# A change to a kernel

A Trainium2 kernel in Tile. Each change is traced through the code before it is run; then its result is given, and at the end why.

## The inputs

From the reference program:

~~~python
D_MODEL = 2048
BATCH = 1
SEQ = 256
DEPTH = 2
GRID_W = 64
HEAD_DIM = 128
NA_HEADS = 4
NA_WIN_ROWS = 8
NA_WIN_COLS = 16
MLA_HEADS = 6
MLA_Q_RANK = 512
MLA_KV_RANK = 256
MLA_NOPE = 128
MLA_ROPE = 64
MLA_V = 128
MLA_Q_BLOCK = 128
ROPE_THETA = 10000.0
SWA_HEADS = 6
SWA_KV_HEADS = 2
SWA_WINDOW = 128
SWA_BLOCK = 128
D_A = NA_HEADS * HEAD_DIM
D_B = MLA_HEADS * MLA_V
D_C = SWA_HEADS * HEAD_DIM
D_MIX = D_A + D_B + D_C
IN_A = 3 * D_A
IN_B = MLA_Q_RANK + MLA_KV_RANK + MLA_ROPE
IN_C = (SWA_HEADS + 2 * SWA_KV_HEADS) * HEAD_DIM
D_IN = IN_A + IN_B + IN_C
D_FF = -(-8 * D_MODEL // (3 * 256)) * 256
DEEPNORM_ALPHA = (2 * DEPTH) ** 0.25
DEEPNORM_BETA = (8 * DEPTH) ** -0.25
LN_EPS = 1e-5
RMS_EPS = 1e-6
NEG_INF = -1e30
kernel_name = "hybrid_parallel_heads_encoder"
_drawn_inputs = setup_inputs
def setup_inputs(seed: int = 0) -> dict:
    key = jax.random.key(seed)
    ks = jax.random.split(key, 20)
    L, D = DEPTH, D_MODEL
    nrm = jax.random.normal
    beta = DEEPNORM_BETA
    col_scale = np.ones((D_IN,), dtype=np.float32)
    col_scale[2 * D_A:3 * D_A] = beta
    v_c0 = IN_A + IN_B + (SWA_HEADS + SWA_KV_HEADS) * HEAD_DIM
    col_scale[v_c0:v_c0 + SWA_KV_HEADS * HEAD_DIM] = beta
    ukv_scale = np.ones((MLA_HEADS, MLA_NOPE + MLA_V), dtype=np.float32)
    ukv_scale[:, MLA_NOPE:] = beta
    ukv_scale = ukv_scale.reshape(-1)
    return {
        "x": nrm(ks[0], (BATCH, SEQ, D), jnp.float32),
        "c": nrm(ks[1], (BATCH, D), jnp.float32),
        "w_ada": nrm(ks[2], (L, D, 6 * D), jnp.float32) * (0.1 * D ** -0.5),
        "b_ada": nrm(ks[3], (L, 6 * D), jnp.float32) * 0.01,
        "w_in": nrm(ks[4], (L, D, D_IN), jnp.float32) * (D ** -0.5) * jnp.asarray(col_scale),
        "na_rpb": nrm(ks[5], (L, NA_HEADS, 2 * NA_WIN_ROWS - 1, 2 * NA_WIN_COLS - 1), jnp.float32) * 0.1,
        "mla_q_norm": 1.0 + 0.02 * nrm(ks[6], (L, MLA_Q_RANK), jnp.float32),
        "mla_kv_norm": 1.0 + 0.02 * nrm(ks[7], (L, MLA_KV_RANK), jnp.float32),
        "mla_w_uq": nrm(ks[8], (L, MLA_Q_RANK, MLA_HEADS * (MLA_NOPE + MLA_ROPE)), jnp.float32) * (MLA_Q_RANK ** -0.5),
        "mla_w_ukv": nrm(ks[9], (L, MLA_KV_RANK, MLA_HEADS * (MLA_NOPE + MLA_V)), jnp.float32) * (MLA_KV_RANK ** -0.5) * jnp.asarray(ukv_scale),
        "swa_sink": nrm(ks[10], (L, SWA_HEADS), jnp.float32) * 0.5,
        "out_norm_g": 1.0 + 0.02 * nrm(ks[11], (L, D_MIX), jnp.float32),
        "w_o": nrm(ks[12], (L, D_MIX, D), jnp.float32) * (D_MIX ** -0.5) * beta,
        "ln1_g": 1.0 + 0.02 * nrm(ks[13], (L, D), jnp.float32),
        "ln1_b": 0.02 * nrm(ks[14], (L, D), jnp.float32),
        "w_gu": nrm(ks[15], (L, D, 2 * D_FF), jnp.float32) * (D ** -0.5),
        "w_down": nrm(ks[16], (L, D_FF, D), jnp.float32) * (D_FF ** -0.5) * beta,
        "ln2_g": 1.0 + 0.02 * nrm(ks[17], (L, D), jnp.float32),
        "ln2_b": 0.02 * nrm(ks[18], (L, D), jnp.float32),
    }
def setup_inputs(seed=0):
    import zlib
    import numpy as np
    out = dict(_drawn_inputs(seed))
    spreads = {}
    factors = {'na_rpb': 3.061,
     'mla_q_norm': 8.0,
     'mla_kv_norm': 6.67,
     'swa_sink': 8.0,
     'out_norm_g': 5.299}
    for name, (base, spread) in spreads.items():
        noise = np.random.default_rng([zlib.crc32(name.encode()), seed]).standard_normal(out[name].shape)
        drawn = base * np.exp(spread * noise) if base else spread * noise
        out[name] = __import__('jax').numpy.asarray(drawn.astype(out[name].dtype))
    for name, factor in factors.items():
        out[name] = (out[name] * factor).astype(out[name].dtype)
    return out
~~~

## The kernel

This version passes the check below.

~~~python
import math
from contextlib import ExitStack
import numpy as np
import concourse.bass as bass
import concourse.tile as tile
from concourse import mybir
from concourse._compat import with_exitstack
F32 = mybir.dt.float32
F32R = mybir.dt.float32r
AF = mybir.ActivationFunctionType
ALU = mybir.AluOpType
AX = mybir.AxisListType
PSUM = bass.MemoryType.PSUM
P = 128
D = 2048
S = 256
L = 2
KT = D // P
GRID_W = 64
WIN_COLS = 16
A_HEADS = 4
B_HEADS = 6
C_HEADS = 6
C_KV = 2
ROPE = 64
D_FF = 5632
NFF = D_FF // P
FFG = 4
GSZ = NFF // FFG
ALPHA = (2 * L) ** 0.25
LN_EPS = 1e-5
RMS_EPS = 1e-6
BIG = 1e30
SC_AC = 128 ** -0.5
SC_B = 192 ** -0.5
NVEC = 96 + 64 + 4 + 2 + 16
HK = KT // 2
HB, KO = 6, 12
KS, NS = 11, 12
EARLY = (22, 20, 21, 16, 17, 18, 19, 14, 15)
def _stream0():
    seq = [(n, k) for k in range(HK) for n in range(8)]
    for j in range(HK):
        seq += [(EARLY[j], k) for k in range(HK)]
        seq += [(n, HK + j) for n in range(4)]
    for n in EARLY[HK:]:
        seq += [(n, k) for k in range(HK)]
    for n in (4, 5, 6, 7) + EARLY:
        seq += [(n, k) for k in range(HK, KT)]
    for n in range(8, 14):
        seq += [(n, k) for k in range(KT)]
    return seq
def _stream_gu0():
    seq = [(n, k) for k in range(KS) for n in range(HB)]
    for n in range(HB, NS):
        seq += [(n, k) for k in range(KS)]
    for n in range(NS):
        seq += [(n, k) for k in range(KS, KT)]
    return seq
def _stream_head():
    return [(n, k) for k in range(KO) for n in range(HB)] + [(n, k) for n in range(HB) for k in range(KO, KT)]
def _pieces(t, seq):
    ns, ks = np.array(seq).T
    b = t.reshape(-1, P, KT, P)[ns, :, ks]
    return b.reshape(-1, KT, P, P).transpose(0, 2, 1, 3).reshape(-1, P, KT * P)
T2K, T1K, RAWB, HIB = 28, 24, 4, 4
DEFER = 8
RATE = ((0.19, 0.135, 0.135), (0.04, 0.05, 0.05))
NPOOL = 4
V_ADA, V_LN1G, V_LN1B, V_LN2G, V_LN2B = 0, 96, 112, 128, 144
V_QN, V_KVN, V_GN = 160, 164, 166
C_ID, C_FOLD, C_CS, C_MASK, C_ONES, C_DIST = 0, 128, 256, 512, 576, 704
NCONST = 1088
SLOPES = [float(np.float32(2.0 ** (-8.0 * (i + 1) / C_HEADS))) for i in range(C_HEADS)]
@with_exitstack
def tile_encoder(ctx: ExitStack, tc: tile.TileContext, xT, cB, w_ada, vecs, rpb, sink, consts,
                 w_in, w_va, w_vc, w_uq, w_ukv, w_o, w_gu, w_dn, out):
    nc = tc.nc
    pe, ve, ac, po, sy = nc.tensor, nc.vector, nc.scalar, nc.gpsimd, nc.sync
    cst = ctx.enter_context(tc.tile_pool(name="cst", bufs=1))
    wp = ctx.enter_context(tc.tile_pool(name="wp", bufs=1))
    sb = ctx.enter_context(tc.tile_pool(name="sb", bufs=1))
    ps = ctx.enter_context(tc.tile_pool(name="ps", bufs=1, space=PSUM))
    def t2k(name):
        return sb.tile([P, 512], F32, tag="t2k", bufs=T2K, name=name)
    def t2kr(name):
        return sb.tile([P, 512], F32R, tag="t2k", bufs=T2K, name=name)
    def t1k(name):
        return sb.tile([P, S], F32, tag="t1k", bufs=T1K, name=name)
    def tmp(name, tag="tmp", bufs=6):
        return sb.tile([P, S], F32, tag=tag, bufs=bufs, name=name)
    def small(name, n=2):
        return sb.tile([P, n], F32, tag="small", bufs=24, name=name)
    def pg(name):
        return ps.tile([P, 512], F32, tag="g", bufs=4, name=name)
    def pa(tag, bufs, name):
        return ps.tile([P, 512], F32, tag=tag, bufs=bufs, name=name)
    cs = cst.tile([P, NCONST], F32, name="cs")
    ident = cs[:, C_ID:C_ID + P]
    fold = cs[:, C_FOLD:C_FOLD + P]
    cossin = cs[:, C_CS:C_CS + S]
    maskc = cs[:, C_MASK:C_MASK + GRID_W]
    ones = cs[:, C_ONES:C_ONES + P]
    dist = cs[:, C_DIST:C_DIST + 384]
    cond = cst.tile([P, D], F32, name="cond")
    crow = wp.tile([P, D], F32, tag="raw", bufs=RAWB, name="crow")
    sy.dma_start(out=crow[:1], in_=cB)
    vec = cst.tile([P, L * NVEC], F32, name="vec")
    sy.dma_start(out=vec, in_=vecs)
    snk = cst.tile([P, L * C_HEADS], F32, name="snk")
    nsnk = cst.tile([P, L * C_HEADS], F32, name="nsnk")
    def late_constants():
        sy.dma_start(out=cs, in_=consts)
        sy.dma_start(out=snk, in_=sink)
        ve.tensor_scalar(out=nsnk, in0=snk, scalar1=-1.0, scalar2=None, op0=ALU.mult)
    one = tmp("one")
    ve.memset(one, 1.0)
    for i in range(0, D, 512):
        cb = pg(f"cond{i}")
        pe.matmul(cb[:], lhsT=one[:1, :P], rhs=crow[:1, i:i + 512], start=True, stop=True)
        ac.activation(out=cond[:, i:i + 512], in_=cb[:], func=AF.Silu)
    xspin = cst.tile([P, 512], F32R, name="xspin")
    ac.activation(out=xspin, in_=cond[:, :512], func=AF.Copy)
    eps_ln = cst.tile([P, 1], F32, name="eps_ln")
    ve.memset(eps_ln, LN_EPS / (ALPHA * ALPHA))
    warm = cst.tile([P, 1], F32, name="warm")
    eps_rms = cst.tile([P, 1], F32, name="eps_rms")
    ve.memset(eps_rms, RMS_EPS)
    ax = cst.tile([P, KT, S], F32, name="ax")
    def vcol(l, c, n=1):
        return vec[:, l * NVEC + c:l * NVEC + c + n]
    mods = {}
    for l in range(L):
        for part in range(6):
            mods[l, part] = cst.tile([P, KT], F32, name=f"mod{l}_{part}")
    gate = [None]
    last_mm = [None]
    ada_pending = ([(0, p, k) for k in range(KT) for p in (1, 0)]
                   + [(0, 2, k) for k in range(KT)]
                   + [(0, p, k) for k in range(KT) for p in (4, 3)]
                   + [(0, 5, k) for k in range(KT)]
                   + [(1, p, k) for p in (1, 0, 2, 4, 3, 5) for k in range(KT)])
    def ada_group(l, part):
        return 1 if l == 0 and part == 1 else 4 if l == 0 else KT
    def ada_finish(l, part, c0, n):
        m = mods[l, part][:, c0:c0 + n]
        if part in (2, 5):
            ve.tensor_scalar(out=m, in0=m, scalar1=1.0, scalar2=1.0 / ALPHA, op0=ALU.add, op1=ALU.mult)
        elif part in (1, 4):
            ac.activation(out=m, in_=m, func=AF.Copy, bias=1.0)
    def ada(n):
        for _ in range(n):
            if not ada_pending:
                return
            l, part, k = ada_pending.pop(0)
            w = wp.tile([P, D], F32, tag="raw", bufs=RAWB, name=f"ada{l}_{part}_{k}")
            sy.dma_start(out=w, in_=w_ada[l, part * KT + k])
            with after(gate[0]), tc.high_priority(100 if l == 0 and part < 2 else -1000):
                ve.tensor_tensor_reduce(out=w, in0=w, in1=cond, op0=ALU.mult, op1=ALU.add, scale=1.0,
                                        scalar=vcol(l, V_ADA + part * KT + k), accum_out=mods[l, part][:, k:k + 1])
            g = ada_group(l, part)
            if k % g == g - 1:
                ada_finish(l, part, k + 1 - g, g)
    credit = [0.0, 0.0]
    def need(l, part, k=KT - 1):
        g = ada_group(l, part)
        k += g - 1 - k % g
        while (l, part, k) in ada_pending:
            ada(1)
    def pace(us):
        credit[0] += credit[1] * us
        while credit[0] >= 1.0:
            credit[0] -= 1.0
            ada(1)
    uid = [0]
    def raw_ins(i):
        return i.ins if hasattr(i, "ins") else i
    def after(*ins):
        st = ExitStack()
        for i in ins:
            if i is not None:
                st.enter_context(tc.issue_after(i))
        return st
    def wload(src, cols, splits, gates=(), lo_eng=None):
        uid[0] += 1
        u = uid[0]
        pace(5.2 * cols / 2048)
        raw = wp.tile([P, 2048], F32, tag="raw", bufs=RAWB, name=f"raw{u}")
        sy.dma_start(out=raw[:, :cols], in_=src)
        res = []
        c0 = 0
        for i, n in enumerate(splits):
            hi = wp.tile([P, 1024], F32R, tag="hi", bufs=HIB, name=f"hi{u}_{i}")
            lo = wp.tile([P, 1024], F32R, tag="lo", bufs=HIB, name=f"lo{u}_{i}")
            eng = lo_eng[i] if lo_eng else ve
            with after(*gates):
                ac.activation(out=hi[:, :n], in_=raw[:, c0:c0 + n], func=AF.Copy)
                eng.tensor_tensor(out=lo[:, :n], in0=raw[:, c0:c0 + n], in1=hi[:, :n].bitcast(F32), op=ALU.subtract)
            res.append((c0, n, hi, lo))
            c0 += n
        def get(c, n):
            for s0, m, hi, lo in res:
                if s0 <= c and c + n <= s0 + m:
                    return hi[:, c - s0:c - s0 + n], lo[:, c - s0:c - s0 + n]
            raise AssertionError
        return get
    def gemm_t(acc, get, c0, X, kts):
        for i, k in enumerate(kts):
            h, lo = get(c0 + i * P, P)
            pe.matmul(acc[:], lhsT=h, rhs=X[k][:], start=(i == 0), stop=False)
            last_mm[0] = raw_ins(pe.matmul(acc[:, :S], lhsT=lo, rhs=X[k][:, :S], start=False,
                                           stop=(i == len(kts) - 1)))
    def gemm_last(acc, get, X, kts):
        ops = []
        for i, k in enumerate(kts):
            h, lo = get(i * P, P)
            ops += [(h, X[k][:, :S]), (h, X[k][:, S:]), (lo, X[k][:, :S])]
        for i, (w, x) in enumerate(ops):
            m_ = pe.matmul(acc[:, :S], lhsT=w, rhs=x, start=(i == 0), stop=(i == len(ops) - 1))
        last_mm[0] = raw_ins(m_)
    def gemm_one(acc, get, c0, X, kts):
        for i, k in enumerate(kts):
            h, lo = get(c0 + i * P, P)
            mm_one(acc, h, lo, X[k], i == 0, i == len(kts) - 1)
    def mm_one(acc, h, lo, x, first, end):
        pe.matmul(acc[:, :S], lhsT=h, rhs=x[:, :S], start=first, stop=False)
        pe.matmul(acc[:, :S], lhsT=h, rhs=x[:, S:], start=False, stop=False)
        last_mm[0] = raw_ins(pe.matmul(acc[:, :S], lhsT=lo, rhs=x[:, :S], start=False, stop=end))
    def take(acc, dst, scale=1.0):
        ac.activation(out=dst, in_=acc[:, :S], func=AF.Copy, scale=scale)
    def take_add(acc, dst, scale=1.0):
        ve.scalar_tensor_tensor(out=dst, in0=acc[:, :S], scalar=scale, in1=dst, op0=ALU.mult, op1=ALU.add)
    def combine(acc, dst, scale=1.0):
        t = tmp(f"cmb{uid[0]}")
        if isinstance(scale, float):
            ac.activation(out=t, in_=acc[:, S:], func=AF.Copy, scale=scale)
        else:
            ac.activation(out=t, in_=acc[:, S:], func=AF.Identity, scale=scale)
        ve.scalar_tensor_tensor(out=dst, in0=acc[:, :S], scalar=scale, in1=t, op0=ALU.mult, op1=ALU.add)
    def combine_add(acc, dst, scale=1.0):
        t = tmp(f"cma{uid[0]}")
        ac.activation(out=t, in_=acc[:, S:], func=AF.Copy, scale=scale)
        po.tensor_tensor(out=dst, in0=dst, in1=t, op=ALU.add)
        ve.scalar_tensor_tensor(out=dst, in0=acc[:, :S], scalar=scale, in1=dst, op0=ALU.mult, op1=ALU.add)
    def split(u, dst):
        ac.activation(out=dst[:, :S], in_=u, func=AF.Copy)
        return ve.tensor_tensor(out=dst[:, S:], in0=u, in1=dst[:, :S].bitcast(F32), op=ALU.subtract)
    def token_stat(sums, n, cols, st):
        for j, s_ in enumerate(sums):
            for h in range(2):
                c = cols[j] + h
                last_mm[0] = raw_ins(pe.matmul(st[:, c:c + 1], lhsT=s_[:, h * P:(h + 1) * P], rhs=n, start=True,
                                               stop=True))
    inv = {}
    for nm in (512, 256, 768, 2048):
        inv[nm] = cst.tile([P, 1], F32, name=f"inv{nm}")
        ve.memset(inv[nm], 1.0 / nm)
    def rms_bcast(sumsq, n, name):
        st = pa("y", 1, f"st_{name}")
        token_stat([sumsq], inv[n], [0], st)
        r = small(f"r_{name}")
        ac.activation(out=r, in_=st[:, 0:2], func=AF.Sqrt, bias=eps_rms[:, 0:1], scale=1.0)
        ve.reciprocal(out=r, in_=r)
        dg = tmp(f"dg_{name}", "dg", 2)
        for h in range(2):
            ve.tensor_scalar(out=dg[:, h * P:(h + 1) * P], in0=ident, scalar1=r[:, h:h + 1], scalar2=None,
                             op0=ALU.mult)
        bc = pa("y", 1, f"bc_{name}")
        pe.matmul(bc[:, :S], lhsT=ones, rhs=dg[:], start=True, stop=True)
        return bc
    def acc_sq(acc_tile, src, first, name):
        if first:
            ac.activation(out=acc_tile, in_=src, func=AF.Square)
        else:
            t = tmp(name)
            ac.activation(out=t, in_=src, func=AF.Square)
            ve.tensor_tensor(out=acc_tile, in0=acc_tile, in1=t, op=ALU.add)
    def attend(name, score, bias, nsink, sinkcol, V, vcol0, yacc):
        pace(3.0)
        sc = pa("s", 2, f"s_{name}")
        score(sc)
        mn = small(f"mn_{name}")
        rs = small(f"rs_{name}")
        pp = sb.tile([P, 2, S], F32, tag="pp", bufs=2, name=f"pp_{name}")
        dg = tmp(f"dg_{name}", "dg", 2)
        for t in range(2):
            st = sc[:, t * S:(t + 1) * S]
            if bias is None:
                ve.tensor_reduce(out=mn[:, t:t + 1], in_=st, axis=AX.X, op=ALU.min)
                src = st
            else:
                ve.tensor_tensor_reduce(out=pp[:, t], in0=st, in1=bias(t), op0=ALU.add, op1=ALU.min,
                                        scale=1.0, scalar=3.0e38, accum_out=mn[:, t:t + 1])
                src = pp[:, t]
            if nsink is not None:
                ve.tensor_tensor(out=mn[:, t:t + 1], in0=mn[:, t:t + 1], in1=nsink, op=ALU.min)
            ac.activation(out=pp[:, t], in_=src, func=AF.Exp, scale=-1.0, bias=mn[:, t:t + 1],
                          accum_out=rs[:, t:t + 1])
        if nsink is not None:
            es = small(f"es_{name}")
            ac.activation(out=es, in_=mn, func=AF.Exp, scale=1.0, bias=sinkcol)
            ve.tensor_tensor(out=rs, in0=rs, in1=es, op=ALU.add)
        ve.reciprocal(out=rs, in_=rs)
        ve.tensor_scalar(out=dg[:, :P], in0=ident, scalar1=rs[:, 0:1], scalar2=None, op0=ALU.mult)
        ac.activation(out=dg[:, P:], in_=ident, func=AF.Copy, scale=rs[:, 1:2])
        ptp = pa("pt", 1, f"ptp_{name}")
        for b in range(2):
            for t in range(2):
                pe.matmul(ptp[:, b * S + t * P:b * S + (t + 1) * P], lhsT=pp[:, t, b * P:(b + 1) * P],
                          rhs=dg[:, t * P:(t + 1) * P], start=True, stop=True)
        pt = sb.tile([P, 512], F32, tag="pts", bufs=2, name=f"pt_{name}")
        ac.activation(out=pt, in_=ptp, func=AF.Copy)
        for b in range(2):
            pe.matmul(yacc, lhsT=V[b][:, vcol0:vcol0 + P], rhs=pt[:, b * S:(b + 1) * S],
                      start=(b == 0), stop=(b == 1))
    def qk_score(q, k):
        def f(sc):
            for t in range(2):
                pe.matmul(sc[:, t * S:(t + 1) * S], lhsT=q[:, t * P:(t + 1) * P], rhs=k[:], start=True, stop=True)
        return f
    def first_x(k):
        ada(2)
        if k % 4 == 0:
            sy.dma_start(out=ax[:, k:k + 4], in_=xT[:, k:k + 4])
        u = tmp(f"u0_{k}")
        ac.activation(out=u, in_=ax[:, k], func=AF.Identity, scale=mods[0, 1][:, k:k + 1],
                      bias=mods[0, 0][:, k:k + 1])
        xk = t2kr(f"X0_{k}")
        split(u, xk)
        return xk
    def rms_scale_split(raws, bc, gcol, name):
        res = []
        for i, r in enumerate(raws):
            ve.scalar_tensor_tensor(out=r, in0=r, scalar=gcol(i), in1=bc[:, :S], op0=ALU.mult, op1=ALU.mult)
            y = t2kr(f"{name}_{i}")
            split(r, y)
            res.append(y)
        return res
    def spin(name, n):
        d_ = pa("s", 2, f"spin{name}")
        with after(last_mm[0]):
            for _ in range(n):
                pe.matmul(d_[:], lhsT=xspin[:, :P], rhs=xspin[:], start=True, stop=True)
    def ln_and_next(l, which, s1, s2, last, q1, a1):
        gb = V_LN1G if which == 1 else V_LN2G
        st = pa("y", 1, f"lnst{l}_{which}")
        spin(f"a{l}_{which}", 6)
        token_stat([s1, s2], inv[2048], [0, 2], st)
        spin(f"b{l}_{which}", 6)
        m = sb.tile([P, 8], F32, tag="lnsm", bufs=2, name=f"lnm{l}_{which}")
        ac.activation(out=m[:, 4:6], in_=st[:, 0:2], func=AF.Square)
        ve.tensor_tensor(out=m[:, 4:6], in0=st[:, 2:4], in1=m[:, 4:6], op=ALU.subtract)
        ac.activation(out=m[:, 6:8], in_=m[:, 4:6], func=AF.Sqrt, bias=eps_ln[:, 0:1], scale=1.0)
        ve.reciprocal(out=m[:, 0:2], in_=m[:, 6:8])
        ve.scalar_tensor_tensor(out=m[:, 2:4], in0=st[:, 0:2], scalar=-1.0, in1=m[:, 0:2],
                                op0=ALU.mult, op1=ALU.mult)
        dg = sb.tile([P, 512], F32, tag="pts", bufs=2, name=f"lndg{l}_{which}")
        bcr = pa("pt", 1, f"lnbr{l}_{which}")
        bcn = pa("y", 1, f"lnbn{l}_{which}")
        for i in range(4):
            d_ = dg[:, i * P:(i + 1) * P]
            if i < 2:
                ve.tensor_scalar(out=d_, in0=ident, scalar1=m[:, i:i + 1], scalar2=None, op0=ALU.mult)
            else:
                ac.activation(out=d_, in_=ident, func=AF.Copy, scale=m[:, i:i + 1])
            if i % 2 == 1:
                last_mm[0] = raw_ins(pe.matmul((bcr if i == 1 else bcn)[:, :S], lhsT=ones,
                                               rhs=dg[:, (i - 1) * P:(i + 1) * P], start=True, stop=True))
        spin(f"c{l}_{which}", 7)
        gates = [(q1, a1), ()]
        if last:
            sbc = sb.tile([P, 512], F32, tag="pts", bufs=2, name="lnsbc")
            ac.activation(out=sbc[:, :S], in_=bcr[:, :S], func=AF.Copy)
            ac.activation(out=sbc[:, S:], in_=bcn[:, :S], func=AF.Copy)
            split_ = KT - NPOOL
            order = list(range(split_))
            for i in range(NPOOL):
                order.insert(3 * i + 2, split_ + i)
            done = set()
            for k in order:
                t = tmp(f"lt{l}_{which}_{k}")
                if k >= split_:
                    po.tensor_tensor(out=t, in0=ax[:, k], in1=sbc[:, :S], op=ALU.mult)
                    po.tensor_tensor(out=t, in0=t, in1=sbc[:, S:], op=ALU.add)
                else:
                    ve.tensor_tensor(out=t, in0=ax[:, k], in1=bcr[:, :S], op=ALU.mult)
                    ve.tensor_tensor(out=t, in0=t, in1=bcn[:, :S], op=ALU.add)
                ac.activation(out=ax[:, k], in_=t, func=AF.Identity, scale=vcol(l, gb + k), bias=vcol(l, gb + KT + k))
                done.add(k)
                j = k - k % 2
                if j in done and j + 1 in done:
                    sy.dma_start(out=out[:, j:j + 2], in_=ax[:, j:j + 2])
            return None, None, None
        sc_, sh_ = (mods[l, 4], mods[l, 3]) if which == 1 else (mods[l + 1, 1], mods[l + 1, 0])
        cf = cst.tile([P, 2, KT], F32, tag="cf", bufs=2, name=f"cf{l}_{which}")
        lg, lb = vcol(l, gb, KT), vcol(l, gb + KT, KT)
        def coef(k0, n):
            a_, b_ = cf[:, 0, k0:k0 + n], cf[:, 1, k0:k0 + n]
            ve.tensor_tensor(out=a_, in0=lg[:, k0:k0 + n], in1=sc_[:, k0:k0 + n], op=ALU.mult)
            ve.tensor_tensor(out=b_, in0=lb[:, k0:k0 + n], in1=sc_[:, k0:k0 + n], op=ALU.mult)
            ve.tensor_tensor(out=b_, in0=b_, in1=sh_[:, k0:k0 + n], op=ALU.add)
        by_k = l == 0 and which == 1
        if not by_k:
            coef(0, KT)
        Xn = {}
        actg = [None]
        def make(k):
            if by_k and k % 4 == 0:
                need(l, 4, k)
                need(l, 3, k)
                coef(k, 4)
            t = tmp(f"lt{l}_{which}_{k}")
            ve.tensor_tensor(out=t, in0=ax[:, k], in1=bcr[:, :S], op=ALU.mult)
            t, t_ = ax[:, k], t
            ve.tensor_tensor(out=t, in0=t_, in1=bcn[:, :S], op=ALU.add)
            u = tmp(f"lu{l}_{which}_{k}")
            xk = t2kr(f"X{l}_{which}_{k}")
            g_, b_ = cf[:, 0, k:k + 1], cf[:, 1, k:k + 1]
            if k < 2:
                a_ = raw_ins(ac.activation(out=xk[:, :S], in_=t, func=AF.Identity, scale=g_, bias=b_))
                if k == 0:
                    actg[0] = a_
                ve.tensor_scalar(out=u, in0=t, scalar1=g_, scalar2=b_, op0=ALU.mult, op1=ALU.add)
                i_ = ve.tensor_tensor(out=xk[:, S:], in0=u, in1=xk[:, :S].bitcast(F32), op=ALU.subtract)
            else:
                ac.activation(out=u, in_=t, func=AF.Identity, scale=g_, bias=b_)
                i_ = split(u, xk)
            later.append((k, l, gb))
            if k == 1:
                gates[1] = (raw_ins(i_), actg[0])
            if k == KT - 1:
                gate[0] = raw_ins(i_)
            Xn[k] = xk
            return xk
        return make, Xn, gates
    later = []
    def affine(n):
        for _ in range(min(n, len(later))):
            k, l_, gb = later.pop(0)
            ac.activation(out=ax[:, k], in_=ax[:, k], func=AF.Identity, scale=vcol(l_, gb + k),
                          bias=vcol(l_, gb + KT + k))
    def residual(l, acc, n, gate_, s1, s2, final, name, one=False):
        if final and (n == KT - 1 or one):
            ve.scalar_tensor_tensor(out=ax[:, n], in0=acc[:, :S], scalar=gate_, in1=ax[:, n], op0=ALU.mult, op1=ALU.add)
        else:
            t = tmp(f"rt_{name}")
            ac.activation(out=t, in_=acc[:, S:], func=AF.Identity, scale=gate_)
            po.tensor_tensor(out=ax[:, n], in0=ax[:, n], in1=t, op=ALU.add)
            ve.scalar_tensor_tensor(out=ax[:, n], in0=acc[:, :S], scalar=gate_, in1=ax[:, n], op0=ALU.mult, op1=ALU.add)
        if final:
            if n == 0:
                ac.activation(out=s1, in_=ax[:, n], func=AF.Copy)
                ac.activation(out=s2, in_=ax[:, n], func=AF.Square)
            else:
                q = tmp(f"rq_{name}")
                i1 = ac.activation(out=q, in_=ax[:, n], func=AF.Square)
                (ve if n == KT - 1 or one else po).tensor_tensor(out=s1, in0=s1, in1=ax[:, n], op=ALU.add)
                d1 = ve.tensor_tensor(out=s2, in0=s2, in1=q, op=ALU.add)
                return raw_ins(d1), raw_ins(i1)
        return None
    allk = list(range(KT))
    made, X, gates = first_x, {}, None
    class Stream:
        def __init__(self, seq, src, name, gates=None, one=False):
            self.seq, self.src, self.name, self.gates = seq, src, name, gates
            self.pos, self.at, self.cur, self.one = 0, -1, None, one
        def mm(self, acc, n, k, first, end):
            assert self.seq[self.pos] == (n, k)
            self.load()
            i = self.pos
            h, lo = self.cur((i % KT) * P, P)
            self.pos += 1
            if self.one:
                mm_one(acc, h, lo, X[k], first, end)
                return
            pe.matmul(acc[:], lhsT=h, rhs=X[k][:], start=first, stop=False)
            last_mm[0] = raw_ins(pe.matmul(acc[:, :S], lhsT=lo, rhs=X[k][:, :S], start=False, stop=end))
        def load(self):
            i = self.pos
            if i % KT == 0 and i != self.at:
                self.at = i
                g_ = self.gates[min(i // KT, 1)] if self.gates else ()
                self.cur = wload(self.src[i // KT], 2048, (1024, 1024), g_)
        def tile(self, n, k0, k1):
            acc = pg(f"{self.name}_{n}_{k0}")
            for k in range(k0, k1):
                self.mm(acc, n, k, k == k0, k == k1 - 1)
            return acc
    def head_block(src, made, gates, name):
        accs = [pg(f"{name}_{i}") for i in range(4)] + [pa("s", 2, f"{name}_{i}") for i in range(4, HB)]
        st = Stream(_stream_head(), src, name, gates)
        for n, k in st.seq:
            st.load()
            if k not in X:
                X[k] = made(k)
            st.mm(accs[n], n, k, k == 0, k == KT - 1)
        return accs
    st_in = Stream(_stream0(), w_in[0], "in0", one=True)
    for l in range(L):
        def w_in_tile(n, dst, scale=1.0):
            if l == 0:
                if n in EARLY:
                    take_add(st_in.tile(n, HK, KT), dst, scale)
                else:
                    take(st_in.tile(n, 0, KT), dst, scale)
                return
            get = wload(w_in[l, n], 2048, (1024, 1024))
            affine(2)
            acc = pg(f"in{l}_{n}")
            gemm_t(acc, get, 0, X, allk)
            combine(acc, dst, scale)
        def product(acc, get, c0, X_, kts, dst, scale=1.0):
            if l == 0:
                gemm_one(acc, get, c0, X_, kts)
                take(acc, dst, scale)
            else:
                gemm_t(acc, get, c0, X_, kts)
                combine(acc, dst, scale)
        def v_proj(src, width, npieces, name, p0=0, p1=None, V=None):
            acc = [pg(f"v{name}{l}_{h}_{p0}") for h in range(2)]
            per = KT // npieces
            p1 = p1 or npieces
            for p_ in range(p0, p1):
                get = wload(src[l, p_], 2048, (1024, 1024))
                for j in range(per):
                    k = p_ * per + j
                    hi, lo = get(j * width, width)
                    for h in range(2):
                        xh = X[k][:, h * P:(h + 1) * P]
                        xl = X[k][:, S + h * P:S + (h + 1) * P]
                        o = acc[h][:, :width]
                        pe.matmul(o, lhsT=xh, rhs=hi, start=(k == p0 * per), stop=False)
                        pe.matmul(o, lhsT=xh, rhs=lo, start=False, stop=False)
                        pe.matmul(o, lhsT=xl, rhs=hi, start=False, stop=(k == p1 * per - 1))
            if V is not None:
                for h in range(2):
                    ve.tensor_tensor(out=V[h][:, :width], in0=acc[h][:, :width], in1=V[h][:, :width], op=ALU.add)
                return V
            V = []
            for h in range(2):
                v = t2k(f"V{name}{l}_{h}")
                ac.activation(out=v[:, :width], in_=acc[h][:, :width], func=AF.Copy)
                V.append(v)
            return V
        qa = [t1k(f"qa{l}_{h}") for h in range(A_HEADS)]
        ka = [t1k(f"ka{l}_{h}") for h in range(A_HEADS)]
        nba = sb.tile([P, A_HEADS, 384], F32, tag="nba", bufs=1, name=f"nba{l}")
        cq = [t1k(f"cq{l}_{i}") for i in range(4)]
        ckv = [t1k(f"ckv{l}_{i}") for i in range(2)]
        kr = t1k(f"kr{l}")
        kc = [t1k(f"kc{l}_{h}") for h in range(C_KV)]
        early = dict(zip(EARLY, [kr] + ckv + cq + kc))
        def x_of(k):
            X[k] = made(k)
            return X[k]
        if l == 0:
            def others(i):
                return [pa("s", 2, f"in{l}_{i}_{j}") for j in (0, 1)] + [pa("pt", 1, f"in{l}_{i}_2"), pa("y", 1, f"in{l}_{i}_3")]
            accs = [pg(f"in{l}_{i}") for i in range(4)] + others(0)
            dsts = [(q_, -SC_AC) for q_ in qa] + [(k_, 1.0) for k_ in ka]
            for k in range(HK):
                x_of(k)
                for n in range(8):
                    st_in.mm(accs[n], n, k, k == 0, k == HK - 1)
            for acc, (d_, sc_) in zip(accs, dsts):
                take(acc, d_, sc_)
            accs = others(1)
            for j in range(HK):
                n = EARLY[j]
                take(st_in.tile(n, 0, HK), early[n])
                if j == 2:
                    Va = v_proj(w_va, 512, 4, "a", 0, 2)
                x_of(HK + j)
                for i in range(4):
                    st_in.mm(accs[i], i, HK + j, j == 0, j == HK - 1)
            for n in EARLY[HK:]:
                take(st_in.tile(n, 0, HK), early[n])
            credit[1] = RATE[l][0]
            for acc, (d_, sc_) in zip(accs, dsts):
                take_add(acc, d_, sc_)
            for n in range(4, 8):
                if n == 4:
                    late_constants()
                    sy.dma_start(out=nba, in_=rpb[l])
                take_add(st_in.tile(n, HK, KT), *dsts[n])
        else:
            sy.dma_start(out=nba, in_=rpb[l])
            X = {}
            dsts = [(q_, -SC_AC) for q_ in qa] + [(k_, 1.0) for k_ in ka]
            accs = head_block(w_in[l], made, gates, f"in{l}")
            credit[1] = RATE[l][0]
            for acc, (d_, sc_) in zip(accs, dsts):
                combine(acc, d_, sc_)
            for n in range(HB, 2 * A_HEADS):
                w_in_tile(n, *dsts[n])
        for h in range(A_HEADS):
            nv = nba[:, h].rearrange("p (r c) -> p r c", c=GRID_W)
            ve.scalar_tensor_tensor(out=nv, in0=nv, scalar=-1.0,
                                    in1=maskc.unsqueeze(1).to_broadcast([P, 6, GRID_W]),
                                    op0=ALU.mult, op1=ALU.add)
        Va = v_proj(w_va, 512, 4, "a", 2, 4, Va) if l == 0 else v_proj(w_va, 512, 4, "a")
        Y = [None] * KT
        def group(name, heads, run_head, gofs, kofs):
            ys = []
            sq = t1k(f"sq{name}{l}")
            for h in range(heads):
                yp = pa("y", 1, f"y{name}{l}_{h}")
                run_head(h, yp[:, :S])
                y = t1k(f"yr{name}{l}_{h}")
                ac.activation(out=y, in_=yp[:, :S], func=AF.Copy)
                acc_sq(sq, y, h == 0, f"ysq{name}{l}_{h}")
                ys.append(y)
            bc = rms_bcast(sq, heads * P, f"{name}{l}")
            for i, y in enumerate(rms_scale_split(ys, bc, lambda i: vcol(l, V_GN + kofs + i), f"Y{name}{l}")):
                Y[kofs + i] = y
        def head_a(h, yacc):
            attend(f"a{l}_{h}", qk_score(qa[h], ka[h]),
                   lambda t: nba[:, h, (2 - 2 * t) * GRID_W:(6 - 2 * t) * GRID_W], None, None, Va, h * P, yacc)
        group("a", A_HEADS, head_a, 0, 0)
        sqk = t1k(f"sqk{l}")
        sqq = t1k(f"sqq{l}")
        w_in_tile(22, kr)
        ve.tensor_tensor(out=kr, in0=kr, in1=cossin, op=ALU.mult)
        kpp = pa("pt", 1, f"kpp{l}")
        pe.matmul(kpp[:, :S], lhsT=fold, rhs=kr[:], start=True, stop=True)
        kpe = t1k(f"kpe{l}")
        ac.activation(out=kpe, in_=kpp[:, :S], func=AF.Copy)
        for i in range(2):
            w_in_tile(20 + i, ckv[i])
            acc_sq(sqk, ckv[i], i == 0, f"sqkt{l}_{i}")
        bc = rms_bcast(sqk, 256, f"kv{l}")
        Xkv = rms_scale_split(ckv, bc, lambda i: vcol(l, V_KVN + i), f"Xkv{l}")
        for i in range(4):
            w_in_tile(16 + i, cq[i])
            acc_sq(sqq, cq[i], i == 0, f"sqqt{l}_{i}")
        bc = rms_bcast(sqq, 512, f"q{l}")
        Xq = rms_scale_split(cq, bc, lambda i: vcol(l, V_QN + i), f"Xq{l}")
        get = wload(w_ukv[l, :, 0:1536], 1536, (768, 768))
        kn = []
        for h in range(B_HEADS):
            acc = pg(f"kn{l}_{h}")
            k_ = t1k(f"kn{l}_{h}")
            product(acc, get, h * 256, Xkv, [0, 1], k_)
            kn.append(k_)
        get = wload(w_ukv[l, :, 1536:3072], 1536, (768, 768))
        vb = sb.tile([P, 2, 768], F32, tag="nba", bufs=1, name=f"vb{l}")
        Vb = [vb[:, h] for h in range(2)]
        for h in range(2):
            for j in range(2):
                acc = pg(f"vb{l}_{h}_{j}")
                o = acc[:, :384]
                for k in range(2):
                    hi, lo = get(k * 768 + j * 384, 384)
                    xh = Xkv[k][:, h * P:(h + 1) * P]
                    xl = Xkv[k][:, S + h * P:S + (h + 1) * P]
                    pe.matmul(o, lhsT=xh, rhs=hi, start=(k == 0), stop=False)
                    pe.matmul(o, lhsT=xh, rhs=lo, start=False, stop=False)
                    pe.matmul(o, lhsT=xl, rhs=hi, start=False, stop=(k == 1))
                ac.activation(out=Vb[h][:, j * 384:(j + 1) * 384], in_=o, func=AF.Copy)
        qn, qp = [], []
        for g in range(3):
            get = wload(w_uq[l, g], 2048, (1024, 1024))
            for j in range(2):
                h = 2 * g + j
                acc = pg(f"qn{l}_{h}")
                q_ = t1k(f"qn{l}_{h}")
                product(acc, get, (2 * j) * 512, Xq, [0, 1, 2, 3], q_, -SC_B)
                qn.append(q_)
                acc = pg(f"qp{l}_{h}")
                q_ = t1k(f"qp{l}_{h}")
                product(acc, get, (2 * j + 1) * 512, Xq, [0, 1, 2, 3], q_, -SC_B)
                ve.tensor_tensor(out=q_, in0=q_, in1=cossin, op=ALU.mult)
                qp.append(q_)
        def head_b(h, yacc):
            def score(sc):
                for t in range(2):
                    o = sc[:, t * S:(t + 1) * S]
                    pe.matmul(o, lhsT=qn[h][:, t * P:(t + 1) * P], rhs=kn[h][:], start=True, stop=False)
                    pe.matmul(o, lhsT=qp[h][:, t * P:(t + 1) * P], rhs=kpe[:], start=False, stop=True)
            attend(f"b{l}_{h}", score, None, None, None, Vb, h * P, yacc)
        group("b", B_HEADS, head_b, 0, 4)
        qc = [t1k(f"qc{l}_{h}") for h in range(C_HEADS)]
        for h in range(C_KV):
            w_in_tile(14 + h, kc[h])
        for h in range(C_HEADS):
            w_in_tile(8 + h, qc[h], -SC_AC)
        Vc = v_proj(w_vc, 256, 2, "c")
        def head_c(h, yacc):
            nb = sb.tile([P, 384], F32, tag="nbc", bufs=2, name=f"nbc{l}_{h}")
            po.tensor_scalar(out=nb, in0=dist, scalar1=SLOPES[h], scalar2=None, op0=ALU.mult)
            g = h // (C_HEADS // C_KV)
            attend(f"c{l}_{h}", qk_score(qc[h], kc[g]), lambda t: nb[:, (1 - t) * P:(1 - t) * P + S],
                   nsnk[:, l * C_HEADS + h:l * C_HEADS + h + 1], snk[:, l * C_HEADS + h:l * C_HEADS + h + 1],
                   Vc, g * P, yacc)
        group("c", C_HEADS, head_c, 0, 10)
        affine(KT)
        s1 = sb.tile([P, S], F32, tag="s1", bufs=1, name=f"s1_{l}_1")
        s2 = sb.tile([P, S], F32, tag="s2", bufs=1, name=f"s2_{l}_1")
        for n in range(KT):
            need(l, 2, KT - 1 if l else n)
            if n == KT - 4:
                need(l, 3, KT - 1 if l else KT - 1 - DEFER // 2)
                credit[1] = 0.0
            get = wload(w_o[l, n], 2048, (1024, 1024))
            acc = pg(f"o{l}_{n}")
            if n == KT - 1 or l == 0:
                gemm_last(acc, get, Y, allk)
            else:
                gemm_t(acc, get, 0, Y, allk)
            r_ = residual(l, acc, n, mods[l, 2][:, n:n + 1], s1, s2, True, f"o{l}_{n}", l == 0)
            if n == KT - 3:
                lastr = r_
        made, X, gates = ln_and_next(l, 1, s1, s2, False, *lastr)
        s1 = sb.tile([P, S], F32, tag="s1", bufs=1, name=f"s1_{l}_2")
        s2 = sb.tile([P, S], F32, tag="s2", bufs=1, name=f"s2_{l}_2")
        X = {}
        parts = {}
        if l == 0:
            accs = [pg(f"gu0_h{i}") for i in range(4)] + [pa("s", 2, f"gu0_h{i}") for i in range(4, HB)]
            st_gu = Stream(_stream_gu0(), w_gu[0], "gu0", gates, one=True)
            for k in range(KS):
                for n in range(HB):
                    st_gu.load()
                    if k not in X:
                        X[k] = made(k)
                    st_gu.mm(accs[n], n, k, k == 0, k == KS - 1)
            for n in range(NS):
                parts[n] = t1k(f"gup{n}")
                take(accs[n] if n < HB else st_gu.tile(n, 0, KS), parts[n])
                if n >= HB - 1:
                    k0, k1 = [KS + (KT - KS) * (n - HB + i) // (NS - HB) for i in (1, 2)]
                    for k in range(k0, min(k1, KT)):
                        X[k] = made(k)
        else:
            head = head_block(w_gu[l], made, gates, f"gu{l}_h")
        mix = {}
        for g in range(FFG):
            credit[1] = RATE[l][1 if g == 0 else 2]
            H = []
            for j in range(GSZ):
                f = g * GSZ + j
                hs = []
                for w in range(2):
                    if 2 * f + w in parts:
                        u = parts[2 * f + w]
                        take_add(st_gu.tile(2 * f + w, KS, KT), u)
                        hs.append(u)
                        continue
                    if 2 * f + w < HB and l:
                        acc = head[2 * f + w]
                    else:
                        get = wload(w_gu[l, 2 * f + w], 2048, (1024, 1024))
                        acc = pg(f"gu{l}_{f}_{w}")
                        gemm_t(acc, get, 0, X, allk)
                    u = t1k(f"gu{l}_{f}_{w}")
                    combine(acc, u)
                    hs.append(u)
                if 2 * f >= NS:
                    affine(2)
                ac.activation(out=hs[0], in_=hs[0], func=AF.Silu)
                ve.tensor_tensor(out=hs[1], in0=hs[0], in1=hs[1], op=ALU.mult)
                hk = t2kr(f"H{l}_{f}")
                split(hs[1], hk)
                H.append(hk)
                if g == FFG - 1:
                    for n in range(2 * j, min(2 * j + 2, KT)):
                        need(l, 5, KT - 1 if l else n)
                        ve.scalar_tensor_tensor(out=ax[:, n], in0=mix[n], scalar=mods[l, 5][:, n:n + 1],
                                                in1=ax[:, n], op0=ALU.mult, op1=ALU.add)
            c1 = (GSZ + 1) // 2
            credit[1] = RATE[l][2]
            for n in range(KT):
                if g == FFG - 1 and n == 2:
                    ac.activation(out=warm, in_=eps_ln, func=AF.Sqrt)
                if g == FFG - 1 and n == KT - 5:
                    if l + 1 < L:
                        need(l + 1, 0)
                        need(l + 1, 1)
                    credit[1] = 0.0
                get = wload(w_dn[l, g, n], GSZ * P, (c1 * P, (GSZ - c1) * P))
                acc = pg(f"dn{l}_{g}_{n}")
                if g == FFG - 1 and n == KT - 1:
                    gemm_last(acc, get, H, list(range(GSZ)))
                else:
                    gemm_t(acc, get, 0, H, list(range(GSZ)))
                if g < FFG - 1:
                    if g == 0:
                        mix[n] = t1k(f"mix{l}_{n}")
                        combine(acc, mix[n])
                    else:
                        combine_add(acc, mix[n])
                    continue
                r_ = residual(l, acc, n, mods[l, 5][:, n:n + 1], s1, s2, g == FFG - 1, f"dn{l}_{g}_{n}")
                if n == KT - 3:
                    lastr = r_
        made, X, gates = ln_and_next(l, 2, s1, s2, l == L - 1, *lastr)
_OUT = (P, KT, S)
def _feature_cols(a):
    a = np.asarray(a)
    return a.reshape(-1, P).T
def _lhs_tiles(w):
    k, n = w.shape
    t = w.reshape(k // P, P, n // P, P).transpose(2, 1, 0, 3)
    return np.ascontiguousarray(t).reshape(n // P, P, k)
def _pack(inp):
    f = {k: np.asarray(v) for k, v in inp.items()}
    a = {}
    a["xT"] = np.ascontiguousarray(f["x"][0].T.reshape(KT, P, S).transpose(1, 0, 2))
    a["cB"] = np.ascontiguousarray(f["c"].reshape(1, D))
    a["w_ada"] = np.ascontiguousarray(f["w_ada"].transpose(0, 2, 1)).reshape(L, 96, P, D)
    vecs = []
    for l in range(L):
        for nm in ("b_ada", "ln1_g", "ln1_b", "ln2_g", "ln2_b", "mla_q_norm", "mla_kv_norm", "out_norm_g"):
            vecs.append(_feature_cols(f[nm][l]))
    a["vecs"] = np.ascontiguousarray(np.concatenate(vecs, axis=1))
    nrel = 2 * WIN_COLS - 1
    pad = np.zeros((L, A_HEADS, 15, 2 * GRID_W - 1), np.float32)
    lo = GRID_W - WIN_COLS
    pad[..., lo:lo + nrel] = f["na_rpb"]
    rel = np.arange(GRID_W)[None, :] - np.arange(GRID_W)[:, None] + GRID_W - 1
    toep = pad[..., rel]
    halves = [toep[:, :, 5 - j:11 - j].transpose(0, 3, 1, 2, 4) for j in range(2)]
    a["rpb"] = np.ascontiguousarray(np.concatenate(halves, axis=1)).reshape(L, P, A_HEADS, 384)
    a["sink"] = np.ascontiguousarray(np.broadcast_to(f["swa_sink"].reshape(1, L * C_HEADS), (P, L * C_HEADS)))
    con = np.zeros((P, NCONST), np.float32)
    con[:, C_ID:C_ID + P] = np.eye(P)
    con[:, C_FOLD:C_FOLD + P] = np.tile(np.eye(ROPE), (2, 2))
    half = ROPE // 2
    invf = np.float32(10000.0) ** (-np.arange(half, dtype=np.float32) / np.float32(half))
    ang = np.arange(S, dtype=np.float32)[None, :] * invf[:, None].astype(np.float32)
    co, si = np.cos(ang), np.sin(ang)
    con[:, C_CS:C_CS + S] = np.concatenate([co, co, -si, si], axis=0)
    col = np.arange(GRID_W)
    c0 = np.clip(col - WIN_COLS // 2, 0, GRID_W - WIN_COLS)
    inside = (col[None, :] >= c0[:, None]) & (col[None, :] < c0[:, None] + WIN_COLS)
    con[:, C_MASK:C_MASK + GRID_W] = np.tile(np.where(inside, 0.0, BIG), (2, 1))
    con[:, C_ONES:C_ONES + P] = 1.0
    dist = np.abs(np.arange(P)[:, None] - (np.arange(384)[None, :] - P)).astype(np.float32)
    con[:, C_DIST:C_DIST + 384] = np.where(dist <= P, dist, np.float32(1e34))
    a["consts"] = con
    w_in, w_va, w_vc, w_uq, w_ukv, w_o, w_gu, w_dn = [], [], [], [], [], [], [], []
    for l in range(L):
        w = f["w_in"][l]
        b0, c0_ = 1536, 1536 + 832
        kr = w[:, b0 + 768:b0 + 832]
        krs = np.concatenate([kr, kr[:, half:], kr[:, :half]], axis=1)
        wt = np.concatenate([w[:, 0:1024], w[:, c0_:c0_ + 1024], w[:, b0:b0 + 768], krs], axis=1)
        t = _lhs_tiles(wt)
        if l == 0:
            t = _pieces(t, _stream0())
        else:
            t[:HB] = _pieces(t, _stream_head())
        w_in.append(t)
        va = w[:, 1024:1536].reshape(4, 4, P, 512).transpose(0, 2, 1, 3)
        w_va.append(va.reshape(4, P, 2048))
        vc = w[:, c0_ + 1024:c0_ + 1280].reshape(2, 8, P, 256).transpose(0, 2, 1, 3)
        w_vc.append(vc.reshape(2, P, 2048))
        uq = f["mla_w_uq"][l].reshape(512, B_HEADS, 192)
        pe_ = uq[:, :, 128:]
        uq = np.concatenate([uq, pe_[:, :, half:], pe_[:, :, :half]], axis=2).reshape(512, B_HEADS * 256)
        t = _lhs_tiles(uq).reshape(3, 4, P, 512).transpose(0, 2, 1, 3)
        w_uq.append(t.reshape(3, P, 2048))
        ukv = f["mla_w_ukv"][l].reshape(256, B_HEADS, 256)
        kn = _lhs_tiles(np.ascontiguousarray(ukv[:, :, :128]).reshape(256, 768)).transpose(1, 0, 2).reshape(P, 1536)
        vv = np.ascontiguousarray(ukv[:, :, 128:]).reshape(2, P, 768).transpose(1, 0, 2).reshape(P, 1536)
        w_ukv.append(np.concatenate([kn, vv], axis=1))
        wo = f["w_o"][l].reshape(KT, P, D).reshape(D, D)
        w_o.append(_lhs_tiles(wo))
        g = _lhs_tiles(f["w_gu"][l]).reshape(2, NFF, P, D)
        g = np.ascontiguousarray(g.transpose(1, 0, 2, 3)).reshape(2 * NFF, P, D)
        m, seq = (HB, _stream_head()) if l else (NS, _stream_gu0())
        g[:m] = _pieces(g, seq)
        w_gu.append(g)
        d = f["w_down"][l].reshape(FFG, GSZ, P, KT, P).transpose(0, 3, 2, 1, 4)
        w_dn.append(d.reshape(FFG, KT, P, GSZ * P))
    for nm, ls in (("w_in", w_in), ("w_va", w_va), ("w_vc", w_vc), ("w_uq", w_uq), ("w_ukv", w_ukv),
                   ("w_o", w_o), ("w_gu", w_gu), ("w_dn", w_dn)):
        a[nm] = np.ascontiguousarray(np.stack(ls))
    return a
_ORDER = ["xT", "cB", "w_ada", "vecs", "rpb", "sink", "consts", "w_in", "w_va", "w_vc", "w_uq",
          "w_ukv", "w_o", "w_gu", "w_dn"]
def kernel(**inputs):
    import concourse.bacc as bacc
    from concourse.bass_utils import run_bass_kernel_spmd
    packed = _pack(inputs)
    nc = bacc.Bacc("TRN2", target_bir_lowering=False, num_devices=1)
    arrays, args = {}, []
    for nm in _ORDER:
        arr = packed[nm]
        arrays[f"in_{nm}"] = arr
        args.append(nc.dram_tensor(f"in_{nm}", arr.shape, mybir.dt.from_np(arr.dtype), kind="ExternalInput").ap())
    args.append(nc.dram_tensor("out_0", _OUT, F32, kind="ExternalOutput").ap())
    with tile.TileContext(nc) as tc:
        tile_encoder(tc, *args)
    r = run_bass_kernel_spmd(nc, [arrays], core_ids=[0])
    o = np.asarray(r.results[0]["out_0"])
    return np.ascontiguousarray(o.transpose(2, 1, 0)).reshape(1, S, D)
~~~

## The check

Each version is built for the chip and then run in the instruction-level simulator with its race detector on. The run must end, and the outputs must be finite and agree with the reference within bounds. A version can fail by a data race, a semaphore race, a deadlock, NaN or inf, wrong values, a read of memory that it has not written, or a refusal by the build. The simulator fills memory that was never written with NaN and refuses most reads of bytes that still belong to an earlier tile. Tile gives a tile its slot at its first write; tiles of one tag take their slots in the order in which the code first writes them, while other ready work may be reordered; a deadlock over slots is found when the kernel is built. The race detector takes semaphore waits and drains, with what follows from them, as order. Queue order serves between TensorE's matmuls and transposes, except in the row-tile case below; on another engine it does not order a compute instruction's write after an earlier compute instruction's read, whatever the distance. It also counts as data races, when nothing orders them, two engines on one PSUM bank and 32-partition quadrant, reads included; two matmuls from different row tiles of one tiling mode into one bank and quadrant; and two Pool instructions in which different Q7 cores both read or both write the same 16 partitions, the cores being counted from each operand's start partition. A wait on an engine's compute instruction covers its earlier compute instructions. Most reads of SBUF or PSUM bytes last written under another tensor's name are refused, padding included.

## Change 1, to the kernel above

~~~diff
--- before.py
+++ after.py
@@ -148,6 +148,17 @@
             ve.tensor_scalar(out=m, in0=m, scalar1=1.0, scalar2=1.0 / ALPHA, op0=ALU.add, op1=ALU.mult)
         elif part in (1, 4):
             ac.activation(out=m, in_=m, func=AF.Copy, bias=1.0)
+    waiting = []
+    def ada_pass(l, part, k, w):
+        ve.tensor_tensor_reduce(out=w, in0=w, in1=cond, op0=ALU.mult, op1=ALU.add, scale=1.0,
+                                scalar=vcol(l, V_ADA + part * KT + k), accum_out=mods[l, part][:, k:k + 1])
+        g = ada_group(l, part)
+        if k % g == g - 1:
+            ada_finish(l, part, k + 1 - g, g)
+    def ada_flush(ins=None):
+        while waiting:
+            with after(gate[0], ins), tc.high_priority(-1000):
+                ada_pass(*waiting.pop(0))
     def ada(n):
         for _ in range(n):
             if not ada_pending:
@@ -155,18 +166,19 @@
             l, part, k = ada_pending.pop(0)
             w = wp.tile([P, D], F32, tag="raw", bufs=RAWB, name=f"ada{l}_{part}_{k}")
             sy.dma_start(out=w, in_=w_ada[l, part * KT + k])
-            with after(gate[0]), tc.high_priority(100 if l == 0 and part < 2 else -1000):
-                ve.tensor_tensor_reduce(out=w, in0=w, in1=cond, op0=ALU.mult, op1=ALU.add, scale=1.0,
-                                        scalar=vcol(l, V_ADA + part * KT + k), accum_out=mods[l, part][:, k:k + 1])
-            g = ada_group(l, part)
-            if k % g == g - 1:
-                ada_finish(l, part, k + 1 - g, g)
+            if l == 0 and part < 2:
+                with tc.high_priority(100):
+                    ada_pass(l, part, k, w)
+            else:
+                waiting.append((l, part, k, w))
     credit = [0.0, 0.0]
     def need(l, part, k=KT - 1):
         g = ada_group(l, part)
         k += g - 1 - k % g
         while (l, part, k) in ada_pending:
             ada(1)
+        if any(w[:3] == (l, part, k) for w in waiting):
+            ada_flush()
     def pace(us):
         credit[0] += credit[1] * us
         while credit[0] >= 1.0:
@@ -195,9 +207,12 @@
             eng = lo_eng[i] if lo_eng else ve
             with after(*gates):
                 ac.activation(out=hi[:, :n], in_=raw[:, c0:c0 + n], func=AF.Copy)
-                eng.tensor_tensor(out=lo[:, :n], in0=raw[:, c0:c0 + n], in1=hi[:, :n].bitcast(F32), op=ALU.subtract)
+                i_ = eng.tensor_tensor(out=lo[:, :n], in0=raw[:, c0:c0 + n], in1=hi[:, :n].bitcast(F32),
+                                       op=ALU.subtract)
             res.append((c0, n, hi, lo))
             c0 += n
+            if i == 0:
+                ada_flush(raw_ins(i_))
         def get(c, n):
             for s0, m, hi, lo in res:
                 if s0 <= c and c + n <= s0 + m:
~~~

### Trace

**Step 1. The hunks.**
- Hunk 1 adds the list `waiting`, `ada_pass` (the reduce of a raw tile into a column of `mods`, plus `ada_finish`) and `ada_flush(ins)`. The flush traces the queued passes under `after(gate[0], ins)`.
- Hunk 2 changes `ada`: the DMA into a tile of tag `raw` (bufs=RAWB=4) stays. The reduce is immediate only for `l == 0 and part < 2`, otherwise it is queued. `need` flushes when its target is queued.
- Hunk 3 changes `wload`: the first `lo` subtract is kept as `i_` and, at `i == 0`, `ada_flush(raw_ins(i_))` runs. Tags touched are raw, hi and lo.

**Step 2. The immediate branch.** `first_x` calls `ada(2)` for k = 0..15, which is 32 pops. These are exactly the pairs (0,1,k), (0,0,k) at the front of `ada_pending`. All have part < 2, so each is reduced at once at priority 100. `gate[0]` is still `None` there, so its absence from this branch removes no edge. `ada_finish` for part 1 has group 1 and follows each column before `first_x` reads it. The `wload` calls of this phase have `credit[1]` = 0.0 and flush an empty list.

**Step 3. Is every column of `mods` written, in trace order, before its reader?** `waiting` is first in, first out, and a flush empties it.
- `need(0, 2, n)` at n = 0 rounds k to 3. If (0,2,3) is pending it is popped into `waiting`, and then `any(w[:3] == (l, part, k) ...)` flushes.
- At k = 0 in `make`, `need(l, 4, k)` and `need(l, 3, k)` round to 3. Part 3 comes after part 4 in the pending order, so both are covered.
- For layer 1, `need(l + 1, 0)` has (1,1,*) ahead of it. `need(1, 3)` flushes part 4 too, and part 5 has its own `need`.

The bytes of `mods` are therefore written before they are read.

**Step 4. `need` popping more than four tiles before its flush.** A fifth DMA waits for the slot of the first tile. That tile's reduce is traced later, but with `ins=None` its only issue edge goes to `gate[0]`, an earlier instruction. It needs its own DMA, `cond` and `vec`, none of which stands behind the fifth DMA's slot. The scheduler can place it while the DMA is blocked. No cycle arises from this path.

**Step 5. The same question for the flush in `wload`.** The order traced there is:
- `pace(5.2 * cols / 2048)`, which may pop tiles and DMA them into raw slots;
- `raw = wp.tile(... tag="raw", bufs=RAWB ...)` and its DMA;
- hi, then lo, which reads `raw`;
- `ada_flush(raw_ins(i_))`, which traces the queued reduces under `tc.issue_after(i_)`.

Both the subtract and the reduce are on the Vector engine (`lo_eng` is never passed), so each queued reduce gets an edge behind the subtract. The subtract needs `raw`, whose DMA needs a slot. Up to three queued tiles leave one slot that older, unqueued tiles give back. With four queued tiles all four slots are held by tiles whose only reader stands behind `raw`. The question becomes how many tiles can be queued when `raw` is first written.

**Step 6. Counting pops at layer 0.** `credit[1]` becomes RATE[0][0] = 0.19 after the tile of `EARLY[HK:]`. A full `wload` adds 5.2 × 0.19 = 0.988. An `attend` adds 3.0 × 0.19 = 0.57 and has no flush.

Stream position when the rate is set: 64 for the first loop, 8 × (8 + 4) = 96 for the second, 8 for the last early tile, which makes 168.
- n = 4..7 use positions 168..199. Loads occur at 176 and 192: credit total 1.976, one pop.
- `v_proj(w_va, 512, 4, "a", 2, 4, Va)` makes two loads: total 3.952, three pops in all. Each `wload` flushed, so `waiting` is empty after the last one.
- Group a has four heads. Totals are 4.522 (pop 4), 5.092 (pop 5), 5.662 and 6.232 (pop 6). `waiting` now holds 3.
- `w_in_tile(22, kr)` takes positions 200..207. 200 % 16 = 8, so there is no load and no flush.
- `w_in_tile(20, ...)` starts at 208, and 208 % 16 = 0, so `wload` runs. `pace` brings the total to 7.220, which is pop 7. `waiting` holds 4.

The pending list has 160 entries after the first 32, so it is not empty. The queued entries are (0,2,3) to (0,2,6), all with part 2 and hence all deferred. No `need` runs between: the first one after `first_x` stands in the w_o loop.

**Step 7. The slots at that load.** Call the queued tiles w3..w6. They are four consecutive first writes of tag `raw`, and the load's `raw` is the fifth. Slots are given in first-write order, so when `raw` is due, w3..w6 occupy all four slots. None is free until one of their reduces is done. Each reduce has the edge to the subtract `i_` of this load. The chain is: reduce of w3 → subtract → `raw` DMA → a slot → reduce of one of w3..w6. It closes on itself. Priority -1000 cannot loosen it, since the edge is a dependency rather than a preference. Freeing the four slots in another order would not help either, as all four reduces carry the same edge.

**Step 8. Is it a matter of rounding?** The margin at 7.220 is wide, and 6.232 is well above 6. The pattern also recurs: group b has six heads, adding 3.42, and the next `wload` adds 0.988. A sum of 4.408 yields at least four pops, whatever fraction is left over. Group c before the w_o loop gives the same count. In the old text each reduce followed its own DMA with no edge to a later load, so the ring always drained.

**Step 9. Remaining places.** `ada_finish` inside `after(...)` is a Vector op for parts 2 and 5, which the edge covers, and a ScalarE op for parts 1 and 4. `issue_after` binds only instructions on the engine of `ins`, so that op keeps just its data dependence. Operands of the reduce are unchanged: SBUF, fp32, `[P, 2048]`. No tile grows, so space does not change. The final `need(l + 1, 1)` finds its target already flushed.

**Step 10. Weighing.** Stale `mods` columns are excluded by the flush in `need` and the first-in, first-out order. The slot cycle at the first load after group a of layer 0 is certain on every schedule. It is met while the kernel is being built, before any value is computed. The forecast is a deadlock over the four `raw` slots.

Verdict before the run: it deadlocks (chance of passing: 4 in 100).

### Result

The version deadlocked.

~~~text
DeadlockException: Deadlock detected!
Tile nbc0_2_2935 (needed by I-2936, InstTensorScalarPtr from kernel.py::705) is waiting for a slot of tag 'nbc' of pool 'sb' (bufs=2); all of that tag's slots are held by nbc0_0_2861, nbc0_1_2897.
Tile raw18_1458 (needed by I-1459, InstDMACopy from kernel.py::201) is waiting for a slot of tag 'raw' of pool 'wp' (bufs=4); all of that tag's slots are held by ada0_2_3_1276, ada0_2_4_1305, ada0_2_5_1365, ada0_2_6_1456.
If the tiles on a line above must be live at the same time, raise bufs= for their tag or give some of them another tag.
  line 908, in kernel: with tile.TileContext(nc) as tc:
~~~

## Trying a fix

Steps 6 and 7 found it: `raw18` is the load after group a, and `ada0_2_3` to `ada0_2_6` fill the four `raw` slots. The `nbc0_2` line follows from it. At most RAWB - 1 passes may stay queued, so the oldest is traced without the load's edge.

~~~diff
--- before.py
+++ after.py
@@ -156,6 +156,6 @@
         if k % g == g - 1:
             ada_finish(l, part, k + 1 - g, g)
-    def ada_flush(ins=None):
-        while waiting:
+    def ada_flush(ins=None, keep=0):
+        while len(waiting) > keep:
             with after(gate[0], ins), tc.high_priority(-1000):
                 ada_pass(*waiting.pop(0))
@@ -172,4 +172,5 @@
             else:
                 waiting.append((l, part, k, w))
+                ada_flush(keep=RAWB - 1)
     credit = [0.0, 0.0]
     def need(l, part, k=KT - 1):
~~~

After every pop at most three of the four slots wait for a later subtract, so the load's `raw` can have the fourth. A pass released early has edges to earlier code only. Order stays first in, first out, and `need` still empties the queue, so `mods` is complete for its readers. No tile is added. What remains is a fault the build stopped short of, for example from the edges behind gated subtracts; all of those point backwards in the code. Chance of passing: 90 in 100.

The patched version passed the check.

The run confirms that with at most RAWB - 1 passes queued the build finds an order and the values agree; the patched version was not run on a chip. The patch cures the slot cycle without added order. It gives up the edge behind the next load's first subtract for each pass that a fourth entry pushes out, first `ada0_2_3`; only passes pushed out while `need` pops tiles lose nothing, since change 1 flushed those without that edge as well. The cap could also stand in `wload` after `pace`; that form was not run.

## Why change 1 failed

The deciding rule is that a tile keeps its slot until its readers are done, so a reader placed behind a later tile of the same tag needs a slot left over. The slot rule comes from the check's text and the message, the edge from `tc.issue_after` in the code. Before the change, `ada` traced each reduce directly after its DMA, with no edge to a later load.

On a chip. The build stops while the instructions are being ordered, so no program exists and nothing reaches a chip.

The trace in hindsight. Steps 6 and 7 decided it, and they hold: the credit arithmetic and the slot order led to the tiles that the build reported. Step 8's further places, after groups b and c, were never reached by the failing build; the patched version keeps at most three passes queued there too. Step 3's claim that `mods` columns are written before their readers is supported by the passing run, which keeps the same `need` logic and the same first-in, first-out order.

To carry over. When a reader of a tile is deferred behind an instruction of a later tile with the same tag, count the largest number of tiles deferred when that later tile is first written; it must stay below `bufs`. Run the pacing through stretches that pop tiles but never flush.
